# A change to a kernel

A Trainium2 kernel in Tile. Each change is traced through the code before it is run; then its result is given, and at the end why.

## The inputs

From the reference program:

~~~python
D_MODEL = 2048
BATCH = 1
SEQ = 1024
DEPTH = 1
N_MIXERS = 2
EPS = 1e-6
CONV_WIDTH = 3
CONV_DIM = D_MODEL
GLA_HEADS = 4
GLA_KEY_DIM = D_MODEL // 2
GLA_VAL_DIM = D_MODEL
GLA_HEAD_K = GLA_KEY_DIM // GLA_HEADS
GLA_HEAD_V = GLA_VAL_DIM // GLA_HEADS
GLA_GATE_RANK = 16
GATE_LOGIT_NORMALIZER = 16.0
GLA_CHUNK = 64
GLA_IN_DIM = 2 * GLA_KEY_DIM + 2 * GLA_VAL_DIM + GLA_GATE_RANK
kernel_name = "hybrid_shortconv_gla_interleaved"
_drawn_inputs = setup_inputs
def setup_inputs(seed: int = 0) -> dict:
    key = jax.random.key(seed)
    ks = jax.random.split(key, 16)
    nrm = lambda k, shape, s: jax.random.normal(k, shape, jnp.float32) * s
    return {
        "x": nrm(ks[0], (BATCH, SEQ, D_MODEL), 1.0),
        "norm0_w": 1.0 + nrm(ks[1], (D_MODEL,), 0.02),
        "conv0_w_in": nrm(ks[2], (D_MODEL, 4 * CONV_DIM), D_MODEL ** -0.5),
        "conv0_w_conv": nrm(ks[3], (CONV_DIM, CONV_WIDTH), CONV_WIDTH ** -0.5),
        "conv0_w_out": nrm(ks[4], (CONV_DIM, D_MODEL), CONV_DIM ** -0.5),
        "norm1_w": 1.0 + nrm(ks[5], (D_MODEL,), 0.02),
        "gla1_w_in": nrm(ks[6], (D_MODEL, GLA_IN_DIM), D_MODEL ** -0.5),
        "gla1_w_gk2": nrm(ks[7], (GLA_GATE_RANK, GLA_KEY_DIM), GLA_GATE_RANK ** -0.5),
        "gla1_b_gk2": nrm(ks[8], (GLA_KEY_DIM,), 0.01),
        "gla1_gn_w": 1.0 + nrm(ks[9], (GLA_HEAD_V,), 0.02),
        "gla1_w_out": nrm(ks[10], (GLA_VAL_DIM, D_MODEL), GLA_VAL_DIM ** -0.5),
        "norm_f_w": 1.0 + nrm(ks[11], (D_MODEL,), 0.02),
    }
def setup_inputs(seed=0):
    import zlib
    import numpy as np
    out = dict(_drawn_inputs(seed))
    spreads = {}
    factors = {}
    for name, (base, spread) in spreads.items():
        noise = np.random.default_rng([zlib.crc32(name.encode()), seed]).standard_normal(out[name].shape)
        drawn = base * np.exp(spread * noise) if base else spread * noise
        out[name] = __import__('jax').numpy.asarray(drawn.astype(out[name].dtype))
    for name, factor in factors.items():
        out[name] = (out[name] * factor).astype(out[name].dtype)
    return out
~~~

## The kernel

This version passes the check below.

~~~python
from contextlib import ExitStack
import concourse.bass as bass
import concourse.tile as tile
from concourse import mybir
from concourse._compat import with_exitstack
F32 = mybir.dt.float32
F32R = mybir.dt.float32r
AF = mybir.ActivationFunctionType
ALU = mybir.AluOpType
P = 128
T = 1024
D = 2048
NK = D // P
NB = 512
EPS = 1e-6
KB1 = 4
KB2 = 2
LOOKAHEAD = 2
@with_exitstack
def hybrid_kernel(
    ctx: ExitStack,
    tc: tile.TileContext,
    x: bass.AP,
    x_t: bass.AP,
    norm0_w: bass.AP,
    w_in: bass.AP,
    w_conv: bass.AP,
    w_out: bass.AP,
    norm_f_w: bass.AP,
    out: bass.AP,
):
    nc = tc.nc
    const = ctx.enter_context(tc.tile_pool(name="const", bufs=1))
    big = ctx.enter_context(tc.tile_pool(name="big", bufs=NK))
    raws = ctx.enter_context(tc.tile_pool(name="raws", bufs=3))
    whs = ctx.enter_context(tc.tile_pool(name="whs", bufs=3))
    wls = ctx.enter_context(tc.tile_pool(name="wls", bufs=3))
    psum = ctx.enter_context(tc.tile_pool(name="psum", bufs=2, space=bass.MemoryType.PSUM))
    dram = ctx.enter_context(tc.tile_pool(name="dram", bufs=1, space=bass.MemoryType.DRAM))
    n0 = const.tile([P, NK], F32, name="n0")
    wc = const.tile([P, NK, 3], F32, name="wc")
    nc.scalar.dma_start(n0, norm0_w)
    nc.scalar.dma_start(wc, w_conv)
    rstd_dram = dram.tile([T], F32, name="rstd_dram")
    y_dram = [dram.tile([P, T], F32, name=f"y_dram{c}", tag=f"y_dram{c}") for c in range(NK - 1)]
    def split_weights(raw, kb, name):
        wh = whs.tile([P, 1024], F32R, name=f"wh_{name}", tag="wh")
        wl = wls.tile([P, 1024], F32R, name=f"wl_{name}", tag="wl")
        nc.scalar.copy(wh, raw)
        nc.vector.tensor_tensor(wl, raw, wh.bitcast(F32), op=ALU.subtract)
        return wh, wl
    def prep_in(c, pair, kb):
        raw = raws.tile([P, 1024], F32, name=f"wi_{c}_{pair}_{kb}", tag="raw")
        if c == 0 and pair == 0 and kb == 0:
            for ki in range(KB1):
                nc.sync.dma_start(raw[:, ki * 256:(ki + 1) * 256], w_in[c, pair, kb][:, ki * 256:(ki + 1) * 256])
                if ki == 0:
                    load_x(0)
        else:
            nc.sync.dma_start(raw, w_in[c, pair, kb])
        return split_weights(raw, kb, f"{c}_{pair}_{kb}")
    def prep_out(half, j, kb):
        raw = raws.tile([P, 1024], F32, name=f"wo_{half}_{j}_{kb}", tag="raw")
        nc.sync.dma_start(raw, w_out[j, kb])
        return split_weights(raw, kb, f"o{half}_{j}_{kb}")
    preps = [(prep_in, (c, pair, kb)) for c in range(NK) for pair in range(2) for kb in range(NK // KB1)]
    preps += [(prep_out, (half, j, kb)) for half in range(2) for j in range(4) for kb in range(NK // KB2)]
    state = {"next": 0}
    ready = {}
    def prepare(upto):
        while state["next"] < min(upto, len(preps)):
            f, args = preps[state["next"]]
            ready[state["next"]] = f(*args)
            state["next"] += 1
    xs = {}
    def load_x(k):
        xr = raws.tile([P, T], F32, name=f"xr_{k}", tag="raw")
        nc.sync.dma_start(xr, x_t[k * P:(k + 1) * P, :])
        xt = big.tile([P, 2, T], F32R, name=f"xt_{k}", tag="big")
        nc.scalar.activation(xt[:, 0, :], xr, AF.Copy, scale=n0[:, k:k + 1])
        nc.vector.scalar_tensor_tensor(
            xt[:, 1, :], xr, n0[:, k:k + 1], xt[:, 0, :].bitcast(F32), op0=ALU.mult, op1=ALU.subtract
        )
        xs[k] = xt
    chunk = 0
    ys = {}
    with ExitStack() as ph1:
        work = ph1.enter_context(tc.tile_pool(name="work", bufs=1))
        xsq = ph1.enter_context(tc.tile_pool(name="xsq", bufs=2))
        rbc = work.tile([P, T], F32, name="rbc")
        cu = work.tile([P, T + 2], F32, name="cu")
        nc.vector.memset(cu[:, 0:2], 0.0)
        def token_scale():
            ss = const.tile([P, 2, T // P], F32, name="ss")
            xv = x.rearrange("(p j) d -> p j d", j=T // P)
            for j in range(T // P):
                for h in range(2):
                    xt = xsq.tile([P, D // 2], F32, name=f"xsq_{j}_{h}", tag="xsq")
                    nc.gpsimd.dma_start(xt, xv[:, j, h * (D // 2):(h + 1) * (D // 2)])
                    nc.scalar.activation(xt, xt, AF.Square, accum_out=ss[:, h, j:j + 1])
            ms = const.tile([P, T // P], F32, name="ms")
            nc.vector.tensor_tensor(ms, ss[:, 0, :], ss[:, 1, :], op=ALU.add)
            nc.vector.tensor_scalar(ms, ms, 1.0 / D, EPS, op0=ALU.mult, op1=ALU.add)
            pw = const.tile([P, T // P], F32, name="pw")
            nc.vector.memset(pw, -0.5)
            rs = const.tile([P, T // P], F32, name="rs")
            nc.gpsimd.tensor_tensor(rs, ms, pw, op=ALU.pow)
            nc.gpsimd.dma_start(rstd_dram.rearrange("(p j) -> p j", j=T // P), rs)
            nc.gpsimd.dma_start(rbc, rstd_dram.partition_broadcast(P))
        conv = None
        for c in range(NK):
            for pair in range(2):
                ps = psum.tile([P, 4, NB], F32, name=f"ps_{c}_{pair}", tag="ps")
                last = c == NK - 1 and pair == 1
                for kb in range(NK // KB1):
                    prepare(chunk + 1 if chunk == 0 else chunk + 1 + LOOKAHEAD)
                    wh, wl = ready.pop(chunk)
                    for ki in range(KB1):
                        k = kb * KB1 + ki
                        if k not in xs:
                            load_x(k)
                        xt = xs[k]
                        for g in range(2):
                            ws = slice((ki * 2 + g) * P, (ki * 2 + g + 1) * P)
                            for w, xi in ((wh, 0), (wh, 1), (wl, 0)):
                                for h in range(2):
                                    nc.tensor.matmul(
                                        ps[:, g * 2 + h, :],
                                        w[:, ws],
                                        xt[:, xi, h * NB:(h + 1) * NB],
                                        start=(k == 0 and w is wh and xi == 0),
                                        stop=(k == NK - 1 and w is wl),
                                    )
                        if last:
                            if k < NK - 1:
                                yr = raws.tile([P, T], F32, name=f"yr_{k}", tag="raw")
                                nc.gpsimd.dma_start(yr, y_dram[k])
                                yt = big.tile([P, 2, T], F32R, name=f"yt_{k}", tag="big")
                                nc.scalar.copy(yt[:, 0, :], yr)
                                nc.vector.tensor_tensor(yt[:, 1, :], yr, yt[:, 0, :].bitcast(F32), op=ALU.subtract)
                                ys[k] = yt
                    chunk += 1
                if c == 0 and pair == 0:
                    token_scale()
                p0 = ps[:, 0:2, :].rearrange("p h n -> p (h n)")
                p1 = ps[:, 2:4, :].rearrange("p h n -> p (h n)")
                ta = work.tile([P, T], F32, name=f"ta_{c}_{pair}", tag="ta")
                nc.vector.tensor_tensor(ta, p0, rbc, op=ALU.mult)
                if pair == 0:
                    nc.vector.tensor_tensor(cu[:, 2:], p1, rbc, op=ALU.mult)
                    nc.vector.tensor_tensor(cu[:, 2:], cu[:, 2:], ta, op=ALU.mult)
                    conv = work.tile([P, T], F32, name=f"conv_{c}", tag="conv")
                    nc.scalar.activation(conv, cu[:, 0:T], AF.Copy, scale=wc[:, c, 0:1])
                    for i in (1, 2):
                        nc.vector.scalar_tensor_tensor(
                            conv, cu[:, i:i + T], wc[:, c, i:i + 1], conv, op0=ALU.mult, op1=ALU.add
                        )
                else:
                    bg = work.tile([P, T], F32, name=f"bg_{c}", tag="bg")
                    nc.vector.tensor_tensor(bg, p1, rbc, op=ALU.mult)
                    sg = work.tile([P, T], F32, name=f"sg_{c}", tag="sg")
                    nc.scalar.activation(sg, ta, AF.Sigmoid)
                    nc.vector.tensor_tensor(bg, bg, conv, op=ALU.mult)
                    nc.vector.tensor_tensor(ta, ta, sg, op=ALU.mult)
                    nc.vector.tensor_tensor(bg, bg, ta, op=ALU.mult)
                    if c < NK - 1:
                        nc.gpsimd.dma_start(y_dram[c], bg)
                    else:
                        yt = big.tile([P, 2, T], F32R, name=f"yt_{c}", tag="big")
                        nc.scalar.copy(yt[:, 0, :], bg)
                        nc.vector.tensor_tensor(yt[:, 1, :], bg, yt[:, 0, :].bitcast(F32), op=ALU.subtract)
                        ys[c] = yt
    stage = ctx.enter_context(tc.tile_pool(name="stage", bufs=4))
    fin = ctx.enter_context(tc.tile_pool(name="fin", bufs=1))
    wf = fin.tile([P, D], F32, name="wf")
    nc.gpsimd.dma_start(wf, norm_f_w.partition_broadcast(P))
    pw1 = const.tile([P, 1], F32, name="pw1")
    nc.vector.memset(pw1, -0.5)
    for half in range(2):
        st = []
        for t in range(4):
            s = stage.tile([P, D], F32, name=f"st_{half}_{t}", tag="st")
            r0 = (half * 4 + t) * P
            nc.gpsimd.dma_start(s, x[r0:r0 + P, :])
            st.append(s)
        sums = [fin.tile([P, 4], F32, name=f"sums_{half}_{t}") for t in range(4)]
        for j in range(4):
            ps = psum.tile([P, 4, NB], F32, name=f"po_{half}_{j}", tag="ps")
            last = half == 1 and j == 3
            ws = []
            def products(k, t):
                wh, wl = ws[k // KB2]
                cs = slice((k % KB2) * NB, (k % KB2 + 1) * NB)
                r0 = (half * 4 + t) * P
                yt = ys[k]
                for yi, w in ((0, wh), (0, wl), (1, wh)):
                    nc.tensor.matmul(
                        ps[:, t, :],
                        yt[:, yi, r0:r0 + P],
                        w[:, cs],
                        start=(k == 0 and yi == 0 and w is wh),
                        stop=(k == NK - 1 and yi == 1),
                    )
            for kb in range(NK // KB2):
                prepare(chunk + 1 + LOOKAHEAD)
                ws.append(ready.pop(chunk))
                for k in range(kb * KB2, (kb + 1) * KB2):
                    for t in range(4):
                        products(k, t)
                chunk += 1
            for t in range(4):
                cols = slice(j * NB, (j + 1) * NB)
                nc.vector.tensor_tensor(st[t][:, cols], ps[:, t, :], st[t][:, cols], op=ALU.add)
                nc.scalar.activation(ps[:, t, :], st[t][:, cols], AF.Square, accum_out=sums[t][:, j:j + 1])
                if j == 3:
                    tot = fin.tile([P, 1], F32, name=f"tot_{half}_{t}")
                    nc.vector.tensor_reduce(tot, sums[t], axis=mybir.AxisListType.X, op=ALU.add)
                    nc.vector.tensor_scalar(tot, tot, 1.0 / D, EPS, op0=ALU.mult, op1=ALU.add)
                    r = fin.tile([P, 1], F32, name=f"r_{half}_{t}")
                    nc.gpsimd.tensor_tensor(r, tot, pw1, op=ALU.pow)
                    nc.vector.scalar_tensor_tensor(st[t], st[t], r, wf, op0=ALU.mult, op1=ALU.mult)
                    r0 = (half * 4 + t) * P
                    nc.scalar.dma_start(out[r0:r0 + P, :], st[t])
def kernel(**inputs):
    import numpy as np
    import concourse.bacc as bacc
    from concourse.bass_utils import run_bass_kernel_spmd
    x = np.asarray(inputs["x"])
    xf = x.reshape(T, D)
    w_in = np.asarray(inputs["conv0_w_in"]).reshape(NK // KB1, KB1, P, 4, NK, P)[:, :, :, [1, 2, 3, 0]]
    w_in = w_in.reshape(NK // KB1, KB1, P, 2, 2, NK, P).transpose(5, 3, 0, 2, 1, 4, 6)
    w_out = np.asarray(inputs["conv0_w_out"]).reshape(NK // KB2, KB2, P, 4, NB).transpose(3, 0, 2, 1, 4)
    arrays = {
        "x": xf,
        "x_t": xf.T,
        "norm0_w": np.asarray(inputs["norm0_w"]).reshape(NK, P).T,
        "w_in": w_in.reshape(NK, 2, NK // KB1, P, KB1 * 2 * P),
        "w_conv": np.asarray(inputs["conv0_w_conv"]).reshape(NK, P, 3).transpose(1, 0, 2),
        "w_out": w_out.reshape(4, NK // KB2, P, KB2 * NB),
        "norm_f_w": np.asarray(inputs["norm_f_w"]),
    }
    nc = bacc.Bacc("TRN2", target_bir_lowering=False, num_devices=1)
    given, args = {}, []
    for name, a in arrays.items():
        a = np.ascontiguousarray(a)
        given[f"in_{name}_dram"] = a
        args.append(
            nc.dram_tensor(f"in_{name}_dram", a.shape, mybir.dt.from_np(a.dtype), kind="ExternalInput").ap()
        )
    out = nc.dram_tensor("out_0_dram", (T, D), F32, kind="ExternalOutput").ap()
    with tile.TileContext(nc) as tc:
        hybrid_kernel(tc, *args, out)
    r = run_bass_kernel_spmd(nc, [given], core_ids=[0])
    return r.results[0]["out_0_dram"].reshape(x.shape)
~~~

## The check

Each version is built for the chip and then run in the instruction-level simulator with its race detector on. The run must end, and the outputs must be finite and agree with the reference within bounds. A version can fail by a data race, a semaphore race, a deadlock, NaN or inf, wrong values, a read of memory that it has not written, or a refusal by the build. The simulator fills memory that was never written with NaN and refuses most reads of bytes that still belong to an earlier tile. Tile gives a tile its slot at its first write; tiles of one tag take their slots in the order in which the code first writes them, while other ready work may be reordered; a deadlock over slots is found when the kernel is built. The race detector takes semaphore waits and drains, with what follows from them, as order. Queue order serves between TensorE's matmuls and transposes, except in the row-tile case below; on another engine it does not order a compute instruction's write after an earlier compute instruction's read, whatever the distance. It also counts as data races, when nothing orders them, two engines on one PSUM bank and 32-partition quadrant, reads included; two matmuls from different row tiles of one tiling mode into one bank and quadrant; and two Pool instructions in which different Q7 cores both read or both write the same 16 partitions, the cores being counted from each operand's start partition. A wait on an engine's compute instruction covers its earlier compute instructions. Most reads of SBUF or PSUM bytes last written under another tensor's name are refused, padding included.

## Change 1, to the kernel above

~~~diff
--- before.py
+++ after.py
@@ -5,6 +5,7 @@
 from concourse._compat import with_exitstack
 F32 = mybir.dt.float32
 F32R = mybir.dt.float32r
+BF16 = mybir.dt.bfloat16
 AF = mybir.ActivationFunctionType
 ALU = mybir.AluOpType
 P = 128
@@ -16,6 +17,7 @@
 KB1 = 4
 KB2 = 2
 LOOKAHEAD = 2
+WARMUP = 12
 @with_exitstack
 def hybrid_kernel(
     ctx: ExitStack,
@@ -31,7 +33,7 @@
 ):
     nc = tc.nc
     const = ctx.enter_context(tc.tile_pool(name="const", bufs=1))
-    big = ctx.enter_context(tc.tile_pool(name="big", bufs=NK))
+    big = ctx.enter_context(tc.tile_pool(name="big", bufs=2 * NK))
     raws = ctx.enter_context(tc.tile_pool(name="raws", bufs=3))
     whs = ctx.enter_context(tc.tile_pool(name="whs", bufs=3))
     wls = ctx.enter_context(tc.tile_pool(name="wls", bufs=3))
@@ -40,29 +42,42 @@
     n0 = const.tile([P, NK], F32, name="n0")
     wc = const.tile([P, NK, 3], F32, name="wc")
     nc.scalar.dma_start(n0, norm0_w)
-    nc.scalar.dma_start(wc, w_conv)
+    nc.gpsimd.dma_start(wc, w_conv)
+    idle = const.tile([P, NB], BF16, name="idle")
+    nc.vector.memset(idle, 0.0)
+    warm = psum.tile([P, 4, NB], F32, name="warm", tag="ps")
+    for _ in range(WARMUP):
+        nc.tensor.matmul(warm[:, 0, :], idle[:, 0:P], idle, start=True, stop=True)
     rstd_dram = dram.tile([T], F32, name="rstd_dram")
     y_dram = [dram.tile([P, T], F32, name=f"y_dram{c}", tag=f"y_dram{c}") for c in range(NK - 1)]
-    def split_weights(raw, kb, name):
-        wh = whs.tile([P, 1024], F32R, name=f"wh_{name}", tag="wh")
-        wl = wls.tile([P, 1024], F32R, name=f"wl_{name}", tag="wl")
+    def split_weights(raw, name, resident=False):
+        if resident:
+            wh = big.tile([P, 1024], F32R, name=f"wh_{name}", tag="big")
+            wl = big.tile([P, 1024], F32R, name=f"wl_{name}", tag="big")
+        else:
+            wh = whs.tile([P, 1024], F32R, name=f"wh_{name}", tag="wh")
+            wl = wls.tile([P, 1024], F32R, name=f"wl_{name}", tag="wl")
         nc.scalar.copy(wh, raw)
         nc.vector.tensor_tensor(wl, raw, wh.bitcast(F32), op=ALU.subtract)
         return wh, wl
     def prep_in(c, pair, kb):
         raw = raws.tile([P, 1024], F32, name=f"wi_{c}_{pair}_{kb}", tag="raw")
         if c == 0 and pair == 0 and kb == 0:
+            wh = whs.tile([P, 1024], F32R, name="wh_0_0_0", tag="wh")
+            wl = wls.tile([P, 1024], F32R, name="wl_0_0_0", tag="wl")
             for ki in range(KB1):
-                nc.sync.dma_start(raw[:, ki * 256:(ki + 1) * 256], w_in[c, pair, kb][:, ki * 256:(ki + 1) * 256])
-                if ki == 0:
-                    load_x(0)
-        else:
-            nc.sync.dma_start(raw, w_in[c, pair, kb])
-        return split_weights(raw, kb, f"{c}_{pair}_{kb}")
+                cs = slice(ki * 256, (ki + 1) * 256)
+                nc.sync.dma_start(raw[:, cs], w_in[c, pair, kb][:, cs])
+                nc.scalar.copy(wh[:, cs], raw[:, cs])
+                nc.vector.tensor_tensor(wl[:, cs], raw[:, cs], wh[:, cs].bitcast(F32), op=ALU.subtract)
+                load_x(ki)
+            return wh, wl
+        nc.sync.dma_start(raw, w_in[c, pair, kb])
+        return split_weights(raw, f"{c}_{pair}_{kb}")
     def prep_out(half, j, kb):
         raw = raws.tile([P, 1024], F32, name=f"wo_{half}_{j}_{kb}", tag="raw")
         nc.sync.dma_start(raw, w_out[j, kb])
-        return split_weights(raw, kb, f"o{half}_{j}_{kb}")
+        return split_weights(raw, f"o{half}_{j}_{kb}", resident=(half == 1 and j == 3))
     preps = [(prep_in, (c, pair, kb)) for c in range(NK) for pair in range(2) for kb in range(NK // KB1)]
     preps += [(prep_out, (half, j, kb)) for half in range(2) for j in range(4) for kb in range(NK // KB2)]
     state = {"next": 0}
@@ -74,19 +89,32 @@
             state["next"] += 1
     xs = {}
     def load_x(k):
-        xr = raws.tile([P, T], F32, name=f"xr_{k}", tag="raw")
-        nc.sync.dma_start(xr, x_t[k * P:(k + 1) * P, :])
-        xt = big.tile([P, 2, T], F32R, name=f"xt_{k}", tag="big")
-        nc.scalar.activation(xt[:, 0, :], xr, AF.Copy, scale=n0[:, k:k + 1])
-        nc.vector.scalar_tensor_tensor(
-            xt[:, 1, :], xr, n0[:, k:k + 1], xt[:, 0, :].bitcast(F32), op0=ALU.mult, op1=ALU.subtract
-        )
-        xs[k] = xt
+        xr = xstage.tile([P, T], F32, name=f"xr_{k}", tag="xs")
+        xh = big.tile([P, T], F32R, name=f"xh_{k}", tag="big")
+        xl = big.tile([P, T], F32R, name=f"xl_{k}", tag="big")
+        parts = 2 if k == 0 else 1
+        for i in range(parts):
+            cs = slice(i * (T // parts), (i + 1) * (T // parts))
+            nc.sync.dma_start(xr[:, cs], x_t[k * P:(k + 1) * P, cs])
+            nc.scalar.activation(xh[:, cs], xr[:, cs], AF.Copy, scale=n0[:, k:k + 1])
+            nc.vector.scalar_tensor_tensor(
+                xl[:, cs], xr[:, cs], n0[:, k:k + 1], xh[:, cs].bitcast(F32), op0=ALU.mult, op1=ALU.subtract
+            )
+        xs[k] = (xh, xl)
+    def split_y(y, c):
+        both = []
+        for half in range(2):
+            yt = big.tile([P, 2, NB], F32R, name=f"yt_{c}_{half}", tag="big")
+            yc = y[:, half * NB:(half + 1) * NB]
+            nc.scalar.copy(yt[:, 0, :], yc)
+            nc.vector.tensor_tensor(yt[:, 1, :], yc, yt[:, 0, :].bitcast(F32), op=ALU.subtract)
+            both.append(yt)
+        return both
     chunk = 0
     ys = {}
     with ExitStack() as ph1:
         work = ph1.enter_context(tc.tile_pool(name="work", bufs=1))
-        xsq = ph1.enter_context(tc.tile_pool(name="xsq", bufs=2))
+        xstage = ph1.enter_context(tc.tile_pool(name="xstage", bufs=4))
         rbc = work.tile([P, T], F32, name="rbc")
         cu = work.tile([P, T + 2], F32, name="cu")
         nc.vector.memset(cu[:, 0:2], 0.0)
@@ -95,8 +123,8 @@
             xv = x.rearrange("(p j) d -> p j d", j=T // P)
             for j in range(T // P):
                 for h in range(2):
-                    xt = xsq.tile([P, D // 2], F32, name=f"xsq_{j}_{h}", tag="xsq")
-                    nc.gpsimd.dma_start(xt, xv[:, j, h * (D // 2):(h + 1) * (D // 2)])
+                    xt = xstage.tile([P, D // 2], F32, name=f"xsq_{j}_{h}", tag="xs")
+                    nc.sync.dma_start(xt, xv[:, j, h * (D // 2):(h + 1) * (D // 2)])
                     nc.scalar.activation(xt, xt, AF.Square, accum_out=ss[:, h, j:j + 1])
             ms = const.tile([P, T // P], F32, name="ms")
             nc.vector.tensor_tensor(ms, ss[:, 0, :], ss[:, 1, :], op=ALU.add)
@@ -113,32 +141,32 @@
                 ps = psum.tile([P, 4, NB], F32, name=f"ps_{c}_{pair}", tag="ps")
                 last = c == NK - 1 and pair == 1
                 for kb in range(NK // KB1):
-                    prepare(chunk + 1 if chunk == 0 else chunk + 1 + LOOKAHEAD)
+                    prepare(chunk + 1 if chunk < NK // KB1 else chunk + 1 + LOOKAHEAD)
                     wh, wl = ready.pop(chunk)
+                    if chunk < NK // KB1:
+                        for k in range(kb * KB1, (kb + 1) * KB1):
+                            if k not in xs:
+                                load_x(k)
+                        prepare(chunk + 2)
                     for ki in range(KB1):
                         k = kb * KB1 + ki
-                        if k not in xs:
-                            load_x(k)
-                        xt = xs[k]
+                        xh, xl = xs[k]
                         for g in range(2):
                             ws = slice((ki * 2 + g) * P, (ki * 2 + g + 1) * P)
-                            for w, xi in ((wh, 0), (wh, 1), (wl, 0)):
+                            for w, xi in ((wh, xh), (wh, xl), (wl, xh)):
                                 for h in range(2):
                                     nc.tensor.matmul(
                                         ps[:, g * 2 + h, :],
                                         w[:, ws],
-                                        xt[:, xi, h * NB:(h + 1) * NB],
-                                        start=(k == 0 and w is wh and xi == 0),
+                                        xi[:, h * NB:(h + 1) * NB],
+                                        start=(k == 0 and w is wh and xi is xh),
                                         stop=(k == NK - 1 and w is wl),
                                     )
                         if last:
                             if k < NK - 1:
                                 yr = raws.tile([P, T], F32, name=f"yr_{k}", tag="raw")
                                 nc.gpsimd.dma_start(yr, y_dram[k])
-                                yt = big.tile([P, 2, T], F32R, name=f"yt_{k}", tag="big")
-                                nc.scalar.copy(yt[:, 0, :], yr)
-                                nc.vector.tensor_tensor(yt[:, 1, :], yr, yt[:, 0, :].bitcast(F32), op=ALU.subtract)
-                                ys[k] = yt
+                                ys[k] = split_y(yr, k)
                     chunk += 1
                 if c == 0 and pair == 0:
                     token_scale()
@@ -166,10 +194,7 @@
                     if c < NK - 1:
                         nc.gpsimd.dma_start(y_dram[c], bg)
                     else:
-                        yt = big.tile([P, 2, T], F32R, name=f"yt_{c}", tag="big")
-                        nc.scalar.copy(yt[:, 0, :], bg)
-                        nc.vector.tensor_tensor(yt[:, 1, :], bg, yt[:, 0, :].bitcast(F32), op=ALU.subtract)
-                        ys[c] = yt
+                        ys[c] = split_y(bg, c)
     stage = ctx.enter_context(tc.tile_pool(name="stage", bufs=4))
     fin = ctx.enter_context(tc.tile_pool(name="fin", bufs=1))
     wf = fin.tile([P, D], F32, name="wf")
@@ -191,36 +216,48 @@
             def products(k, t):
                 wh, wl = ws[k // KB2]
                 cs = slice((k % KB2) * NB, (k % KB2 + 1) * NB)
-                r0 = (half * 4 + t) * P
-                yt = ys[k]
+                yt = ys[k][half]
                 for yi, w in ((0, wh), (0, wl), (1, wh)):
                     nc.tensor.matmul(
                         ps[:, t, :],
-                        yt[:, yi, r0:r0 + P],
+                        yt[:, yi, t * P:(t + 1) * P],
                         w[:, cs],
                         start=(k == 0 and yi == 0 and w is wh),
                         stop=(k == NK - 1 and yi == 1),
                     )
+            def finish(t):
+                cols = slice(j * NB, (j + 1) * NB)
+                v = st[t][:, cols]
+                nc.vector.tensor_tensor(v, ps[:, t, :], v, op=ALU.add)
+                nc.scalar.activation(ps[:, t, :], v, AF.Square, accum_out=sums[t][:, j:j + 1])
+                if j < 3:
+                    nc.vector.tensor_tensor(v, v, wf[:, cols], op=ALU.mult)
+                    return
+                tot = fin.tile([P, 1], F32, name=f"tot_{half}_{t}")
+                nc.vector.tensor_reduce(tot, sums[t], axis=mybir.AxisListType.X, op=ALU.add)
+                nc.vector.tensor_scalar(tot, tot, 1.0 / D, EPS, op0=ALU.mult, op1=ALU.add)
+                r = fin.tile([P, 1], F32, name=f"r_{half}_{t}")
+                nc.gpsimd.tensor_tensor(r, tot, pw1, op=ALU.pow)
+                r0 = (half * 4 + t) * P
+                a, b = slice(0, D // 2), slice(D // 2, D)
+                nc.scalar.activation(st[t][:, a], st[t][:, a], AF.Copy, scale=r)
+                nc.vector.tensor_scalar(st[t][:, D // 2:3 * NB], st[t][:, D // 2:3 * NB], r, None, op0=ALU.mult)
+                nc.vector.scalar_tensor_tensor(v, v, r, wf[:, cols], op0=ALU.mult, op1=ALU.mult)
+                nc.scalar.dma_start(out[r0:r0 + P, a], st[t][:, a])
+                nc.sync.dma_start(out[r0:r0 + P, b], st[t][:, b])
             for kb in range(NK // KB2):
                 prepare(chunk + 1 + LOOKAHEAD)
                 ws.append(ready.pop(chunk))
-                for k in range(kb * KB2, (kb + 1) * KB2):
-                    for t in range(4):
+                chunk += 1
+                if not last:
+                    for k in range(kb * KB2, (kb + 1) * KB2):
+                        for t in range(4):
+                            products(k, t)
+            for t in range(4):
+                if last:
+                    for k in range(NK):
                         products(k, t)
-                chunk += 1
-            for t in range(4):
-                cols = slice(j * NB, (j + 1) * NB)
-                nc.vector.tensor_tensor(st[t][:, cols], ps[:, t, :], st[t][:, cols], op=ALU.add)
-                nc.scalar.activation(ps[:, t, :], st[t][:, cols], AF.Square, accum_out=sums[t][:, j:j + 1])
-                if j == 3:
-                    tot = fin.tile([P, 1], F32, name=f"tot_{half}_{t}")
-                    nc.vector.tensor_reduce(tot, sums[t], axis=mybir.AxisListType.X, op=ALU.add)
-                    nc.vector.tensor_scalar(tot, tot, 1.0 / D, EPS, op0=ALU.mult, op1=ALU.add)
-                    r = fin.tile([P, 1], F32, name=f"r_{half}_{t}")
-                    nc.gpsimd.tensor_tensor(r, tot, pw1, op=ALU.pow)
-                    nc.vector.scalar_tensor_tensor(st[t], st[t], r, wf, op0=ALU.mult, op1=ALU.mult)
-                    r0 = (half * 4 + t) * P
-                    nc.scalar.dma_start(out[r0:r0 + P, :], st[t])
+                finish(t)
 def kernel(**inputs):
     import numpy as np
     import concourse.bacc as bacc
~~~

### Trace

1. The diff, hunk by hunk.
 - `BF16` and `WARMUP = 12` are added.
 - `big` goes from 16 to 32 slots.
 - `wc` loads from the gpsimd queue. `idle` (bf16 [128,512]) is memset, and `warm` (PSUM tag `ps`) takes 12 matmuls in its first bank.
 - `split_weights` gains `resident`, which draws wh and wl from tag `big`.
 - `prep_in` splits the first chunk in four slices and calls `load_x(ki)` after each. `prep_out` sets resident for half 1, j 3.
 - `load_x` stages in `xstage` (tag `xs`, 4 slots) and makes two 4 KiB tiles, xh and xl. `split_y` makes one tile per token half.
 - `xsq` is dropped; `token_scale` uses `xstage` and the sync queue.
 - The phase 1 loop changes its prefetch bounds and operands.
 - Phase 2 indexes `ys[k][half]`, adds `finish(t)`, runs the last block t-major, and splits the output store.

2. Space in phase 1. `big` is 32 × 4096 = 131072 bytes; `raws`, `whs` and `wls` are 3 × 3 × 4096 = 36864. `const`, with tiles padded to 32 bytes: n0 64, wc 192, idle 1024, ss 64, ms, pw, rs and pw1 32 each, 1472 in all. `work`: cu 4104 padded to 4128, plus rbc, ta, conv, bg and sg at 4096, 24608. `xstage` is 16384. The sum is 210400. The Trainium skill's SBUF page gives about 208 KiB usable, about 212,800 bytes, so about 2,400 remain.

3. Space in phase 2. The first three terms give 169408. `stage` adds 4 × 8192 = 32768. `fin` adds wf 8192 and 24 small tiles at 32 bytes, 768. The total is 211136, leaving about 1,700. The old kernel needed 210112 here, so growth is `idle` alone. PSUM stays at 2 × 8 KiB, the whole 16 KiB.

4. Does `warm` block the accumulators? It takes one `ps` slot, ps_0_0 the other, and ps_0_1 takes warm's slot once the 12 matmuls release it. Nothing waits on reading `warm`. `idle` is written by `nc.vector.memset(idle, 0.0)` before any matmul. Operands are 128 × 128 bf16 stationary and 128 × 512 moving, into one fp32 bank. ps_0_1 restarts every bank with `start=(k == 0 and w is wh and xi is xh)`, so no zero from `warm` is relied on.

5. First chunk. `prepare(1)` runs `prep_in(0,0,0)`. For ki = 0, columns 0..255 are loaded, copied to wh, subtracted into wl, then x tile 0 is loaded; ki = 3 ends at column 1024. All of wh and wl is written. Are `load_x` and `xstage` bound at the call? The first `prepare` happens inside the `with`, after `xstage = ph1.enter_context(...)`, so both closures resolve. For k = 0, `parts = 2` covers columns 0..511 and 512..1023.

6. Prefetch indices. Chunk 0: `prepare(1)`, pop 0, x 0..3 already present, `prepare(2)` makes index 1. Chunk 1: `prepare(2)` does nothing, x 4..7 load, index 2 is prepared. Chunk 3 loads x 12..15 and prepares index 4. Chunk 4 calls `prepare(7)`, making 5 and 6. Live weight tiles are then 4, 5, 6, exactly three slots, and index 6 reuses the slot of chunk 3, whose matmuls precede it. Each popped index exists.

7. Could the sync queue lock up on `xs`? The order of first writes is xr_0..xr_15, then xsq_0_0 onward. xr_4 waits for ACT and DVE to finish xr_0; those need two `big` slots, and x takes exactly 32 in total. xsq tiles wait only for an earlier Square on ACT, which writes in place and into `ss`. No PE result stands in that chain. rbc still follows the pow and the two tracked DRAM transfers, so the ps_0_0 evacuation eventually runs.

8. `big` slots at the end of phase 1. During c = 15, pair 1, after the matmuls for k, `split_y(yr, k)` asks for two slots. xh_k and xl_k have had their last reads in those matmuls, so two slots are freed per k: 0 gives 2, k = 7 gives 2 more, and k = 15 gives the pair for `split_y(bg, 15)`. The raw tile yr_k comes after the prefetch of index chunk + 2, whose weights need the slot of chunk − 1, already consumed. The order closes without a cycle.

9. Do resident weights find room? At half 1, j 2, kb 6, `prepare(chunk + 3)` first reaches half 1, j 3, kb 0. Eight kb blocks need 16 slots. `yt = ys[k][half]` means every yt_c_0 was last read in half 0, so 16 slots are free; yt_c_1 holds the other 16. The demand is exactly 32. In the last block all eight are prepared before the t loop, and none needs a slot that the t loop would release.

10. Stationary columns. yt_c_half holds tokens half·512 onward, and `t * P` runs 0, 128, 256, 384, up to 512. This equals the old `(half * 4 + t) * P` after removing half·512. Starts and stops per bank t are unchanged; in t-major order each bank gets all its 48 matmuls in turn.

11. `finish` arithmetic. For j < 3: v = ps + residual, Square accumulates into `sums`, then `v *= wf`. The Square reads v before that write; both go through the tracked tile, so DVE waits for ACT. At j = 3 the first three blocks already carry wf. ACT scales 0..1023 by r, DVE scales 1024..1535, and the fused operation does v·r·wf on 1536..2047. Every column gets r and wf once, and `sums` precede wf. DVE reads one PSUM tensor only, in the add.

12. New operands there. `scale=r` is a [128,1] fp32 tile, which ACTIVATE takes as a per-partition scale. `tensor_scalar(..., r, None, op0=ALU.mult)` is a one-operation form; the lines shown have no other use of `None`, and the Trainium skill does not say how the builder treats it. It remains a small build risk.

13. PSUM conflicts. In the last block, `finish(t)` reads and writes bank t while TensorE fills bank t + 1. Those are separate 2 KiB banks, and the PSUM page says accesses to different banks run clean. In other blocks all matmuls of a bank precede its add through a tracked dependency.

14. Output. `a` covers 0..1023 from the scalar queue and `b` 1024..2047 from sync, each tracked after its writers. st_1_t reuses st_0_t only after both stores of half 0. The two regions in `out` do not overlap.

15. Weighing. No certain fault was met. The riskiest new access is the resident weights taking `big` slots, closed by `yt = ys[k][half]`, which frees exactly 16. The narrow SBUF margin (about 1,700 bytes) and the `None` operand leave a small chance of a build refusal. The forecast is that the version passes.

Verdict before the run: it passes the check (chance of passing: 87 in 100).

### Result

The version passed the check.

## Why change 1 passed

A near version deadlocked:

~~~text
DeadlockException: Deadlock detected!
Tile wh_o1_3_3_9442 (needed by I-9444, InstTensorCopy from kernel.py::56) is waiting for a slot of tag 'wh' of pool 'whs' (bufs=3); all of that tag's slots are held by wh_o1_3_0_9363, wh_o1_3_1_9393, wh_o1_3_2_9436.
Tile wo_1_3_6_9458 (needed by I-9459, InstDMACopy from kernel.py::75) is waiting for a slot of tag 'raw' of pool 'raws' (bufs=3); all of that tag's slots are held by wo_1_3_3_9440, wo_1_3_4_9446, wo_1_3_5_9452.
If the tiles on a line above must be live at the same time, raise bufs= for their tag or give some of them another tag.
  line 281, in kernel: with tile.TileContext(nc) as tc:
~~~

From that version to this one (the hunks that bear on the fault; 3 others are left out):

~~~diff
--- before.py
+++ after.py
@@ -34,5 +34,5 @@
     nc = tc.nc
     const = ctx.enter_context(tc.tile_pool(name="const", bufs=1))
-    big = ctx.enter_context(tc.tile_pool(name="big", bufs=NK))
+    big = ctx.enter_context(tc.tile_pool(name="big", bufs=2 * NK))
     raws = ctx.enter_context(tc.tile_pool(name="raws", bufs=3))
     whs = ctx.enter_context(tc.tile_pool(name="whs", bufs=3))
@@ -51,7 +51,11 @@
     rstd_dram = dram.tile([T], F32, name="rstd_dram")
     y_dram = [dram.tile([P, T], F32, name=f"y_dram{c}", tag=f"y_dram{c}") for c in range(NK - 1)]
-    def split_weights(raw, kb, name):
-        wh = whs.tile([P, 1024], F32R, name=f"wh_{name}", tag="wh")
-        wl = wls.tile([P, 1024], F32R, name=f"wl_{name}", tag="wl")
+    def split_weights(raw, name, resident=False):
+        if resident:
+            wh = big.tile([P, 1024], F32R, name=f"wh_{name}", tag="big")
+            wl = big.tile([P, 1024], F32R, name=f"wl_{name}", tag="big")
+        else:
+            wh = whs.tile([P, 1024], F32R, name=f"wh_{name}", tag="wh")
+            wl = wls.tile([P, 1024], F32R, name=f"wl_{name}", tag="wl")
         nc.scalar.copy(wh, raw)
         nc.vector.tensor_tensor(wl, raw, wh.bitcast(F32), op=ALU.subtract)
@@ -70,9 +74,9 @@
             return wh, wl
         nc.sync.dma_start(raw, w_in[c, pair, kb])
-        return split_weights(raw, kb, f"{c}_{pair}_{kb}")
+        return split_weights(raw, f"{c}_{pair}_{kb}")
     def prep_out(half, j, kb):
         raw = raws.tile([P, 1024], F32, name=f"wo_{half}_{j}_{kb}", tag="raw")
         nc.sync.dma_start(raw, w_out[j, kb])
-        return split_weights(raw, kb, f"o{half}_{j}_{kb}")
+        return split_weights(raw, f"o{half}_{j}_{kb}", resident=(half == 1 and j == 3))
     preps = [(prep_in, (c, pair, kb)) for c in range(NK) for pair in range(2) for kb in range(NK // KB1)]
     preps += [(prep_out, (half, j, kb)) for half in range(2) for j in range(4) for kb in range(NK // KB2)]
@@ -87,14 +91,24 @@
     def load_x(k):
         xr = xstage.tile([P, T], F32, name=f"xr_{k}", tag="xs")
-        xt = big.tile([P, 2, T], F32R, name=f"xt_{k}", tag="big")
+        xh = big.tile([P, T], F32R, name=f"xh_{k}", tag="big")
+        xl = big.tile([P, T], F32R, name=f"xl_{k}", tag="big")
         parts = 2 if k == 0 else 1
         for i in range(parts):
             cs = slice(i * (T // parts), (i + 1) * (T // parts))
             nc.sync.dma_start(xr[:, cs], x_t[k * P:(k + 1) * P, cs])
-            nc.scalar.activation(xt[:, 0, cs], xr[:, cs], AF.Copy, scale=n0[:, k:k + 1])
+            nc.scalar.activation(xh[:, cs], xr[:, cs], AF.Copy, scale=n0[:, k:k + 1])
             nc.vector.scalar_tensor_tensor(
-                xt[:, 1, cs], xr[:, cs], n0[:, k:k + 1], xt[:, 0, cs].bitcast(F32), op0=ALU.mult, op1=ALU.subtract
+                xl[:, cs], xr[:, cs], n0[:, k:k + 1], xh[:, cs].bitcast(F32), op0=ALU.mult, op1=ALU.subtract
             )
-        xs[k] = xt
+        xs[k] = (xh, xl)
+    def split_y(y, c):
+        both = []
+        for half in range(2):
+            yt = big.tile([P, 2, NB], F32R, name=f"yt_{c}_{half}", tag="big")
+            yc = y[:, half * NB:(half + 1) * NB]
+            nc.scalar.copy(yt[:, 0, :], yc)
+            nc.vector.tensor_tensor(yt[:, 1, :], yc, yt[:, 0, :].bitcast(F32), op=ALU.subtract)
+            both.append(yt)
+        return both
     chunk = 0
     ys = {}
@@ -209,10 +217,9 @@
                 wh, wl = ws[k // KB2]
                 cs = slice((k % KB2) * NB, (k % KB2 + 1) * NB)
-                r0 = (half * 4 + t) * P
-                yt = ys[k]
+                yt = ys[k][half]
                 for yi, w in ((0, wh), (0, wl), (1, wh)):
                     nc.tensor.matmul(
                         ps[:, t, :],
-                        yt[:, yi, r0:r0 + P],
+                        yt[:, yi, t * P:(t + 1) * P],
                         w[:, cs],
                         start=(k == 0 and yi == 0 and w is wh),
~~~

The easiest place to break is the last output block. It runs t-major: for t = 0 alone, `for k in range(NK)` reads all eight wh/wl pairs, and the t = 3 products read them again. None of the eight pairs can be released before all eight exist.

The near version drew them from `whs` and `wls`, with three slots each. The message shows `wh_o1_3_0`, `wh_o1_3_1` and `wh_o1_3_2` holding all three while `wh_o1_3_3` waits. Raw tiles `wo_1_3_3` to `wo_1_3_5` then pile up in front of `wo_1_3_6`.

Here `resident=(half == 1 and j == 3)` sends the eight pairs, 16 tiles, to tag `big`. `bufs=2 * NK` gives 32 slots of 4096 bytes, the same 131072 bytes as 16 slots of 8192. `split_y` makes one tile per token half, and `yt = ys[k][half]` lets the 16 half-0 tiles end with half 0. The 16 half-1 tiles plus the 16 weight tiles fill exactly 32 slots. Each raw tile is freed once its two splits have run.

The deciding rule, that tiles live together need that many slots of their tag, comes from the message. The build ended without that deadlock.

On a chip. No chip run of this version is shown, and a pass in the simulator leaves that open.

The trace in hindsight. Step 9 decided it: 16 slots freed by `yt = ys[k][half]`, 16 needed, 32 in all.

Step 7 is false at "xsq tiles wait only for an earlier Square on ACT". The four `xs` slots last held `xr_12` to `xr_15`, so the first four xsq tiles wait for those tiles' readers: the ScalarE activation and the VectorE `scalar_tensor_tensor`. The twelve later ones wait for a Square. The step's conclusion of no lock-up stands.

Step 12's "no other use of `None`" holds for operands only: the kernel also has `conv = None`.

The result settles two doubts: the build accepts `None` as the second scalar (step 12), and the space sums of 210400 and 211136 bytes fit (steps 2 and 3).

To carry over. When a loop is reordered so that each output tile runs the whole contraction, count the weight tiles that must then live together against the slots of their tag. If they borrow another tag, find the last read of each tile that must give up a slot.
